# A change to a kernel

A Trainium2 kernel in Tile. Each change is traced through the code before it is run; then its result is given, and at the end why.

## The inputs

From the reference program:

~~~python
D_MODEL = 1024
BATCH = 1
SEQ = 256
DEPTH = 2
GRID_W = 64
CTX_LEN = 256
HEAD_DIM = 64
A_Q_HEADS = 6
A_KV_HEADS = 2
B_HEADS = 6
C_GROUPS = 4
C_WIDTH = C_GROUPS * HEAD_DIM
A_Q_W = A_Q_HEADS * HEAD_DIM
A_KV_W = A_KV_HEADS * HEAD_DIM
B_W = B_HEADS * HEAD_DIM
Q_W = A_Q_W + B_W
KV_W = 2 * A_KV_W + 2 * B_W
MIX_W = A_Q_W + B_W + C_WIDTH
PROJ_W = Q_W + KV_W + 3 * C_WIDTH
PROJ_SPLIT = (A_Q_W, Q_W, Q_W + KV_W, Q_W + KV_W + C_WIDTH, Q_W + KV_W + 2 * C_WIDTH)
KV_SPLIT = (A_KV_W, 2 * A_KV_W, 2 * A_KV_W + B_W)
Q_BLOCK = 128
WIN_R = 8
WIN_C = 16
ROPE_FREQS = HEAD_DIM // 4
ROPE_THETA = 10000.0
CONV_W = 3
FFN_DIM = 2816
N_MOD = 9
EPS = 1e-6
SSD_D_INNER = D_MODEL
SSD_HEADDIM = 64
SSD_HEADS = SSD_D_INNER // SSD_HEADDIM
SSD_GROUPS = 2
SSD_STATE = 128
SSD_CONV = 5
SSD_CHUNK = 128
MLSTM_D = D_MODEL
MLSTM_HEADS = 8
MLSTM_HEADDIM = MLSTM_D // MLSTM_HEADS
MLSTM_CHUNK = 128
GLA_HEADS = 4
GLA_DK = D_MODEL // 2
GLA_DV = D_MODEL
GLA_RANK = 16
GLA_TAU = 16.0
def setup_inputs(seed=0):
    out = dict(first_inputs(seed))
    for name, value in second_inputs(seed + 1).items():
        if name != "x":
            out[name + "_2"] = value
    return out
def setup_inputs(seed=0):
    import zlib
    import numpy as np
    out = dict(_drawn_inputs(seed))
    spreads = {}
    factors = {'qk_g': 7.938, 'rpb': 8.0, 'ab_ig_bias_2': 8.0}
    for name, (base, spread) in spreads.items():
        noise = np.random.default_rng([zlib.crc32(name.encode()), seed]).standard_normal(out[name].shape)
        drawn = base * np.exp(spread * noise) if base else spread * noise
        out[name] = jnp.asarray(drawn.astype(out[name].dtype))
    for name, factor in factors.items():
        out[name] = (out[name] * factor).astype(out[name].dtype)
    return out
~~~

## The kernel

This version passes the check below. Parts that the changes do not touch are left out, as marked.

~~~python
from contextlib import nullcontext
import concourse.bass as bass
from concourse import mybir
F32 = mybir.dt.float32
F32R = mybir.dt.float32r
ALU = mybir.AluOpType
ACTF = mybir.ActivationFunctionType
AXX = mybir.AxisListType.X
NFF = 22
NEG = -1.0e30
VEC = {}
_n = 0
# ... lines 13 to 22 left out
for _name, _w in (("id", 128), ("blk", 2), ("one", 1)):
# ... lines 24 to 40 left out
for _name, _w in (("gf", 128), ("gbk", 128), ("rs", 256), ("w2", 512)):
# ... lines 42 to 44 left out
TPB = 8
ADA = []
for _k in range(3):
    for _c in range(8):
        ADA += [_k * 24 + _c, _k * 24 + 8 + _c]
    ADA += [_k * 24 + 16 + _c for _c in range(8)]
class Weights:
    def __init__(self, B, src, nblocks):
        self.B, self.src, self.nb = B, src, nblocks
# ... lines 54 to 61 left out
    def _dma(self):
        nc = self.B.nc
        if self.dma_at < self.nb:
            with self.B.tc.high_priority():
                r = self.B.wraw.tile([128, TPB * 128], F32, tag="raw", name="raw")
                nc.sync.dma_start(out=r, in_=self.src[self.dma_at])
            self.raws[self.dma_at] = r
            self.dma_at += 1
    def _split(self, urgent=True):
        nc = self.B.nc
        b = self.split_at
        if b < self.nb:
            while self.dma_at <= b:
                self._dma()
            r = self.raws.pop(b)
            with self.B.tc.high_priority() if urgent else nullcontext():
                eng = nc.gpsimd if self.aside > 0 else nc.vector
                self.aside = max(0, self.aside - 1)
                b0, b1, pool = self.side
                w = 512 if b0 <= b < b1 else TPB * 128
                self.parts[b] = []
                for o in range(0, TPB * 128, w):
                    if w == 512:
                        hi, lo = self.B.parts(pool, 512, "ck", "ws")
# ... lines 86 to 88 left out
                    nc.scalar.activation(out=hi, in_=r[:, o:o + w], func=ACTF.Copy)
# ... lines 90 to 95 left out
            self.held = False
            self.aside = self.B.ASIDE
            while self.split_at <= min((self.pos - 1) // TPB + self.B.LOOK, self.nb - 1):
                self._split(False)
    def take(self, n=1):
        b, i = divmod(self.pos, TPB)
        assert i + n <= TPB
        if i == 0:
            while self.split_at <= min(b if self.held else b + self.B.LOOK, self.nb - 1):
                self._split()
            self.parts.pop(b - 1, None)
        self.pos += n
        hi, lo, j = self.parts[b][i]
        return hi[:, j * 128:(j + n) * 128], lo[:, j * 128:(j + n) * 128]
    def to(self, b):
        while self.split_at < min(b, self.nb):
# ... lines 112 to 117 stand in the diff
    def __init__(self, tc, A, nblocks, stop=None):
        self.tc, self.nc, self.A = tc, tc.nc, A
        self.nblocks = nblocks
        self.stop = stop
        self.evn = 0
        self.rn = {}
    def v(self, name, i=0, n=1):
        o = VEC[name][0] + i
        return self.vec[:, o:o + n]
    def mm3(self, ps, w, x, first, last):
        mm = self.nc.tensor.matmul
        mm(ps, w[0], x[0], start=first, stop=False)
        mm(ps, w[0], x[1], start=False, stop=False)
        mm(ps, w[1], x[0], start=False, stop=last)
    def mm3t(self, ps, x, w, first, last):
        mm = self.nc.tensor.matmul
        mm(ps, x[0], w[0], start=first, stop=False)
        mm(ps, x[0], w[1], start=False, stop=False)
        mm(ps, x[1], w[0], start=False, stop=last)
    def psum(self, name="mm"):
        return self.ps.tile([128, 512], F32, tag="mm", name=name)
    def psmall(self, name="sm"):
        return self.ps.tile([128, 512], F32, tag="sm", bufs=self.SMB, name=name)
    def act(self, out, in_, func=ACTF.Copy, **kw):
        self.nc.scalar.activation(out=out, in_=in_, func=func, **kw)
    def tt(self, out, a, b, op):
        self.nc.vector.tensor_tensor(out=out, in0=a, in1=b, op=op)
# ... lines 145 to 148 left out
    def ts(self, out, a, s1, s2, op0, op1=None):
        if op1 is None:
            self.nc.vector.tensor_scalar(out=out, in0=a, scalar1=s1, scalar2=None, op0=op0)
        else:
            self.nc.vector.tensor_scalar(out=out, in0=a, scalar1=s1, scalar2=s2, op0=op0, op1=op1)
    def cp(self, out, in_):
        self.nc.vector.tensor_copy(out=out, in_=in_)
    def parts(self, pool, w, tag, name, bufs=None):
        kw = {} if bufs is None else {"bufs": bufs}
        return (pool.tile([128, w], F32R, tag=tag, name=name + "h", **kw),
                pool.tile([128, w], F32R, tag=tag, name=name + "l", **kw))
    def split(self, pool, src, w, tag, name, bufs=None, hi="act", lo="dve"):
        p = self.parts(pool, w, tag, name, bufs)
        if hi == "act":
            self.act(p[0], src)
        else:
            self.cp(p[0], src)
        (self.tt if lo == "dve" else self.gt)(p[1], src, p[0].bitcast(F32), ALU.subtract)
        return p
    def evac(self, out, in_):
        self.evn += 1
        if self.evn % 2:
            self.act(out, in_)
        else:
            self.cp(out, in_)
    def rstd(self, src, n, shape, bias=None):
        t = self.sml.tile(shape, F32, tag="rs%d" % shape[1], bufs=4, name="rs")
        self.act(t, src, ACTF.Sqrt, scale=1.0 / n, bias=self.eps[:shape[0], :] if bias is None else bias)
        self.nc.vector.reciprocal(t, t)
        return t
    def preload(self, func, dep):
        t = self.sml.tile([128, 1], F32, tag="pl", name="pl")
        self.act(t, dep, func, scale=0.0, bias=self.eps)
    def sq(self, src, accum):
        j = self.tmp.tile([128, 512], F32, tag="jk", bufs=1, name="jk")
        w = src.shape[-1]
        self.act(j[:, :w], src, ACTF.Square, accum_out=accum)
    def rms_rows(self, halves, ss=None):
        if ss is None:
            ss = self.sml.tile([128, 2], F32, tag="ss2", bufs=8, name="ss")
            for i in range(2):
                self.sq(halves[i], ss[:, i:i + 1])
        b = self.sml.tile([128, 1], F32, tag="bi", bufs=8, name="bi")
        self.ts(b, ss[:, 0:1], 1.0 / 1024, 1e-6, ALU.mult, ALU.add)
        return self.rstd(ss[:, 1:2], 1024.0, [128, 1], bias=b)
    def wide(self, pool, name, bufs):
        if self.wp is not None:
            return self.wp.tile([128, 512], F32, tag="wd", bufs=4, name=name)
        return pool.tile([128, 512], F32, tag="ck", name=name)
# ... lines 198 to 200 left out
    def pre(self, pool, T, A, shift, by_half=False, need=None):
        nc = self.nc
        nt = T // 128
        hn = {}
        us = {}
        for ss in ((0,), (1,)) if by_half else (tuple(range(T // 256)),):
            for t in range(2 * ss[0], 2 * ss[-1] + 2):
                h = self.ht(t)
                r = self.rn.pop(t) if t in self.rn else self.rms_rows((h[:, 0:512], h[:, 512:1024]))
                hn[t] = [pool.tile([128, 512], F32, tag="hn", bufs=4, name="hn") if by_half else
                         self.wide(pool, "hn", 2 * nt) for i in range(2)]
# ... lines 212 to 214 left out
            for c in range(8):
# ... lines 216 to 233 left out
                self.cp(us[c][0][:, o], x[:, o])
                self.tt(us[c][1][:, o], x[:, o], us[c][0][:, o].bitcast(F32), ALU.subtract)
                yield us[c], o
    def pre1(self, pool, l, k, T, by_half=False, need=None):
        return self.pre(pool, T, lambda c, s: self.Am[l][:, k, c, s:s + 1],
                        lambda c, s: self.mod[l][:, k * 24 + c, s:s + 1], by_half, need)
    def pre2(self, pool, l, k):
        return self.pre(pool, 256, lambda c, s: self.v("ng2", (l * 4 + k) * 8 + c), None)
    def gain_rows(self, G, i):
        cols, ns = G
        g = self.tmp.tile([128, 2, 512], F32, tag="G", bufs=1, name="G")
        for s in range(ns):
            p = self.psmall("gr")
            for c in range(4):
                self.nc.tensor.transpose(p[:, c * 128:(c + 1) * 128],
                                         cols(i * 4 + c, s).to_broadcast([128, 128]), self.ident)
            self.evac(g[:, s, :], p)
        return g
    def gain1(self, l, k, T):
        return lambda c, s: self.Gm[l][:, k, c, s:s + 1], T // 256
    def gain2(self, l, k):
        return lambda c, s: self.v("ng2", (l * 4 + k) * 8 + c), 1
    def out_tile(self, pool, p, g, t, i, yg, ss):
        y = self.wide(pool, "yg", 8) if i == 0 else self.tmp.tile([128, 512], F32, tag="y2", bufs=2, name="y2")
        self.act(y, p, ACTF.Square, accum_out=ss[t][:, i:i + 1])
        self.tt(y, p, g[:, t // 2, :], ALU.mult)
        yg[t, i] = y
    def out_rest(self, yg, ss, t):
        r = self.rms_rows(None, ss[t])
        h = self.ht(t)
        for i in range(2):
            o = slice(i * 512, (i + 1) * 512)
            self.stt(h[:, o], yg[t, i], r, h[:, o], ALU.mult, ALU.add)
        self.rn[t] = self.rms_rows((h[:, 0:512], h[:, 512:1024]))
    def out_half(self, pool, ps, xs, i, G, yg, ss, first=0, tail=4):
        n = len(xs)
        m = tail * i
        for k in range(n - m):
            w = self.W.take(4)
            for t, p in enumerate(ps):
                self.mm3t(p, self.tok(xs[k], t), w, first + k == 0, k == n - 1)
        g = self.gain_rows(G, i)
        if i == 1:
            ws = [self.W.take(4) for _ in range(m - 2)]
# ... lines 278 to 280 left out
            ws += [self.W.take(4) for _ in range(2)]
        for t, p in enumerate(ps):
            if i == 1:
                for k in range(m):
                    self.mm3t(p, self.tok(xs[n - m + k], t), ws[k], first + n - m + k == 0, k == m - 1)
# ... lines 286 to 288 left out
    def new_ss(self, nt):
        return [self.sml.tile([128, 2], F32, tag="ssy", bufs=8, name="ssy") for _ in range(nt)]
    def tok(self, x, t):
        return (x[0][:, t * 128:(t + 1) * 128], x[1][:, t * 128:(t + 1) * 128])
    def out(self, pool, xs, T, G):
        nt = T // 128
        yg, ss = {}, self.new_ss(nt)
        tail = 4
        if pool is self.p1 and nt == 4:
            tail = 8
            end = self.W.pos // TPB + len(xs)
            self.W.side = (end - 4, end, pool)
        for i in range(2):
            self.out_half(pool, [self.psum("po") for _ in range(nt)], xs, i, G, yg, ss, 0, tail)
    def group(self, us, n, T, halves=False):
        ps = [self.psum("gp") for _ in range(n)]
        u, ws = [], []
        for m, (x, o) in enumerate(us):
# ... lines 307 to 309 left out
            if m < 8:
                if halves:
                    self.W.held = True
                u.append(x)
                ws.append([self.W.take() for _ in range(n)])
            for p, w in zip(ps, ws[c]):
                self.mm3(p[:, o], w, (x[0][:, o], x[1][:, o]), c == 0, c == 7)
        return ps, u
    def proj(self, u, T):
        p = self.psum("pj")
        for c in range(8):
            self.mm3(p[:, :T], self.W.take(), (u[c][0][:, :T], u[c][1][:, :T]), c == 0, c == 7)
        return p
    def proj_tm(self, u, nt):
        ps = [self.psum("tm") for _ in range(nt)]
        for c, x in enumerate(u):
            w = self.W.take(4)
# ... lines 327 to 333 stand in the diff
                return
# ... lines 335 to 367 stand in the diff
            if r == 0:
                self.ts(self.Am[l][:, kk, c, :], m[:, 1, :], 1.0, self.v("ng", (l * 6 + 2 * kk) * 8 + c), ALU.add,
                        ALU.mult)
            else:
                self.stt(self.Gm[l][:, kk, c:c + 2, :], m, 0.5 if kk != 1 else 1.0,
# ... lines 373 to 385 stand in the diff
                t = self.tmp.tile([128, 512], F32, tag="t", bufs=2, name="sg")
# ... lines 387 to 394 stand in the diff
            self.out(pool, s, T, G)
    def acst(self, name):
        o, w = ACST[name]
        return self.ac[:, o:o + w]
    def mcst(self, name):
        o, w = MCST[name]
        return self.mc[:, o:o + w]
    def gcst(self, name):
        o, w = GCST[name]
        return self.gc[:, o:o + w]
    def scores(self, pool, q, kz, t, bias):
# ... lines 406 to 438 stand in the diff
        nt = Tq // 128
        pool = self.p1
        if True:
            g8 = self.sml.tile([128, 1], F32, tag="g8", name="g8")
            self.ts(g8, self.v("qkg", 2 * l), 0.125, None, ALU.mult)
            kz = [[pool.tile([128, 512], F32, tag="ck", name="kz") for a in range(2)]
                  for i in range(3)]
            for i in range(3):
                for a in range(2):
                    nc.gpsimd.memset(kz[i][a][64 - 64 * a:128 - 64 * a, :], 0.0)
            gps, u = self.group(self.pre1(pool, l, 1, 512, True), 3, 512, True)
            for j in range(2):
                for a in range(2):
                    self.evac(kz[1 + j][a][64 * a:64 * a + 64, :], gps[1 + j][64 * a:64 * a + 64, :])
            self.ada(gap)
            vt = []
            for p in self.proj_tm(u, 4):
# ... lines 456 to 484 stand in the diff
            def half(T):
# ... lines 486 to 492 stand in the diff
                bt = [pool.tile([128, 384], F32, tag="ck", name="bt") for _ in range(2)]
                for a in range(2):
                    nc.scalar.dma_start(out=bt[a], in_=self.A["bias"][l, j, :, a])
                kb = kz[1 + j % 2]
                if j == 2:
                    p = yield from half(512)
                    for a in range(2):
                        self.evac(kb[a][64 * a:64 * a + 64, :], p[64 * a:64 * a + 64, :])
                    yield
                p = yield from half(Tq)
                qb = pool.tile([128, 512], F32, tag="ck", name="qb")
                self.act(qb[:, :Tq], p[:, :Tq], scale=0.125)
                heads[j] = qb, kb, bt
                yield
            def conv(j):
                p = yield from half(Tq)
                cx = pool.tile([128, 512], F32, tag="ck", name="cx")
                self.act(cx[:, :Tq], p[:, :Tq])
                yield
                p = yield from half(Tq)
                z = pool.tile([128, 512], F32, tag="ck", name="cz")
                self.tt(z[:, :Tq], cx[:, :Tq], p[:, :Tq], ALU.mult)
                wv = lambda i: self.v("cw", (l * 3 + i) * 2 + j)
                self.ts(cx[:, :Tq], z[:, :Tq], wv(1), None, ALU.mult)
                for o in range(0, Tq, 256):
                    self.stt(cx[:, o + 1:o + 256], z[:, o:o + 255], wv(0), cx[:, o + 1:o + 256], ALU.mult, ALU.add)
                    self.stt(cx[:, o:o + 255], z[:, o + 1:o + 256], wv(2), cx[:, o:o + 255], ALU.mult, ALU.add)
                yield
                p = yield from half(Tq)
                self.tt(cx[:, :Tq], cx[:, :Tq], p[:, :Tq], ALU.mult)
                oc.append(self.split(pool, cx[:, :Tq], Tq, "ck", "oc"))
                yield
            def all_of():
                yield from second(0)
                yield from second(1)
                yield from conv(0)
                yield from conv(1)
                while 0 not in done:
                    yield
                yield from second(2)
            others = all_of()
# ... lines 534 to 549 stand in the diff
                self.tt(t[:, 256:], p[:, :256], self.acst("sin"), ALU.mult)
                tt = self.tt if j < 2 else self.gt
                tt(t[:, :256], x[:, :256], self.acst("cos"), ALU.mult)
                tt(x[:, :256], t[:, :256], t[:, 256:], ALU.add)
# ... lines 554 to 572 stand in the diff
                        while j - 3 not in heads:
# ... lines 574 to 589 stand in the diff
            G = self.gain1(l, 1, Tq)
            self.out(pool, oh, Tq, G)
    def ffn2(self, l):
        with self.tc.tile_pool(name=f"f2_{l}", bufs=60) as pool:
            ps, u = self.group(self.pre2(pool, l, 2), 4, 256)
            s = []
            for m in range(NFF):
                cs = []
                for b in range(2):
                    p = ps[2 * m + b] if m < 2 else self.proj(u, 256)
                    c = pool.tile([128, 256], F32, tag="cv", bufs=6, name="cv")
                    ch = b * NFF + m
                    wv = lambda i: self.v("fcw", (l * 3 + i) * 44 + ch)
                    self.act(c, p[:, :256], ACTF.Identity, scale=wv(1), bias=self.v("fcb", l * 44 + ch))
                    self.stt(c[:, 1:], p[:, 0:255], wv(0), c[:, 1:], ALU.mult, ALU.add)
                    self.stt(c[:, 0:255], p[:, 1:256], wv(2), c[:, 0:255], ALU.mult, ALU.add)
                    cs.append(c)
                self.act(cs[0], cs[0], ACTF.Gelu_apprx_tanh)
                self.tt(cs[0], cs[0], cs[1], ALU.mult)
                s.append(self.split(pool, cs[0], 256, "ck", "s"))
            self.preload(ACTF.Sqrt, s[-1][0][:, 0:1].bitcast(F32))
            G = self.gain2(l, 3)
            self.out(pool, s, 256, G)
    def to_features(self, pool, tms, gain, c, out, nb):
        nc = self.nc
        p = self.psmall("tf")
        for t in range(2):
            nc.tensor.transpose(p[:, t * 128:(t + 1) * 128], tms[t], self.ident)
        x = self.tmp.tile([128, 512], F32, tag="t", bufs=2, name="tfx")
        self.act(x[:, :256], p[:, :256], scale=self.v(gain, c))
        out.append(self.split(pool, x[:, :256], 256, "ck", "mx", hi="dve"))
    def decay(self, pool, X, Y, mask):
        nc = self.nc
        p = self.psmall("dc")
        for i in range(4):
            nc.tensor.transpose(p[:, i * 128:(i + 1) * 128], X[:, i:i + 1].to_broadcast([128, 128]), self.ident)
        e = pool.tile([128, 4, 128], F32, tag="dec", bufs=6, name="dec")
        for i in range(4):
            self.stt(e[:, i, :], p[:, i * 128:(i + 1) * 128], Y[:, i:i + 1], mask, ALU.add, ALU.min)
        self.act(e, e, ACTF.Exp)
        return e
    def log1p_exp(self, x, shape):
        t = [self.sml.tile(shape, F32, tag="lp%d" % i, bufs=1, name="lp") for i in range(3)]
        self.stt(t[0], x, -1.0, x, ALU.mult, ALU.min)
        self.act(t[0], t[0], ACTF.Exp)
        self.ts(t[1], t[0], 1.0, None, ALU.add)
        self.act(t[2], t[1], ACTF.Ln)
        self.stt(t[1], t[1], -1.0, t[0], ALU.add, ALU.subtract)
        self.tt(t[2], t[2], t[1], ALU.subtract)
        return t[2]
    def mixer0(self):
        nc, tc = self.nc, self.tc
        MUL, ADD, SUB, MIN, MAX = ALU.mult, ALU.add, ALU.subtract, ALU.min, ALU.max
        with tc.tile_pool(name="mx0", bufs=1) as sp, tc.tile_pool(name="mck", bufs=32) as ck:
            self.wp = ck
            self.mc = sp.tile([128, NMCST], F32, name="mc")
            nc.scalar.dma_start(out=self.mc, in_=self.A["mcst"])
            small = lambda shape, name: sp.tile(shape, F32, tag=name, name=name)
            gps, u = self.group(self.pre2(ck, 0, 0), 4, 256)
            pd = self.psum("pd")
            w = [self.W.take() for _ in range(8)]
            G = small([128, 2, 64], "G")
# ... lines 652 to 655 left out
            self.tt(G, pd[:, :128].rearrange("p (t c) -> p t c", t=2),
                    self.v("r64", 0, 64).unsqueeze(1).to_broadcast([128, 2, 64]), ADD)
            X = small([128, 2, 48], "Xg")
            self.cp(X[:, :, 0:32], G[:, :, 0:32])
            self.cp(X[:, :, 32:48], G[:, :, 48:64])
# ... lines 661 to 664 left out
            self.ts(ldt.rearrange("p a b c -> p (a b c)"), dt.rearrange("p a b -> p (a b)"), 1e-37, None, MAX)
            self.act(ldt, ldt, ACTF.Ln)
            av = small([128, 32], "av")
            self.act(av, self.v("alog", 0, 32), ACTF.Exp)
# ... lines 669 to 674 left out
            pc = self.psmall("pc")
# ... lines 676 to 680 left out
            self.cp(cum.rearrange("p a b c -> p (a b c)"), pc[:, :96])
# ... lines 682 to 922 left out
                    s = self.tmp.tile([128, 512], F32, tag="jk", bufs=1, name="sqm")
# ... lines 924 to 932 left out
            po = {}
# ... lines 934 to 955 left out
            C1.append(sp.tile([128, 2, 8, 129], F32, tag="xc", name="C1"))
# ... lines 957 to 992 left out
    def mixer1(self):
        nc, tc = self.nc, self.tc
        MUL, ADD, SUB, MIN, MAX = ALU.mult, ALU.add, ALU.subtract, ALU.min, ALU.max
        with tc.tile_pool(name="mx1", bufs=1) as pool, tc.tile_pool(name="gck", bufs=32) as ck:
# ... lines 997 to 999 left out
            gps, u = self.group(self.pre2(ck, 1, 0), 4, 256)
# ... lines 1001 to 1027 left out
                    nc.vector.tensor_tensor_scan(view(x), self.gcst("rs"), view(e), 0.0, MUL, ADD)
# ... lines 1029 to 1080 left out
            def outs(h):
                for t in range(2):
                    p = self.psmall("go")
                    vt = vv[t][:, h * 256:(h + 1) * 256]
# ... lines 1085 to 1110 left out
            def norm(hh):
                r = self.rstd(ss[:, 4 * hh:4 * hh + 4], 256.0, [128, 4])
                self.ts(r, r, 0.5, None, MUL)
                for h in (2 * hh, 2 * hh + 1):
                    for t in range(2):
                        ov = oo[t][:, h * 256:(h + 1) * 256]
                        i = 2 * (h % 2) + t
                        self.stt(ov, ov, r[:, i:i + 1], sr[t][:, h * 256:(h + 1) * 256], MUL, MUL)
            def to_mix(hh):
                for c in range(4 * hh, 4 * hh + 4):
                    self.to_features(ck, [oo[t][:, c * 128:(c + 1) * 128] for t in range(2)], "cn", c, mix, 16)
            po = {}
            def w_out():
                for k in range(4):
                    for i in range(2):
                        w = self.W.take(4)
                        for t in range(2):
                            self.mm3t(po[t, i], self.tok(mix[k], t), w, k == 0, False)
                        yield
            wo = w_out()
            def more(n):
                for _ in range(n):
                    next(wo, None)
            pr_qk(0, gps[1:3])
            cumulate()
            pr_qk(1, (gps[3], None))
# ... lines 1137 to 1148 left out
            for _ in outs(0):
# ... lines 1150 to 1154 left out
            for _ in outs(1):
# ... lines 1156 to 1162 left out
            norm(0)
# ... lines 1164 to 1167 left out
            for t in range(2):
                for i in range(2):
                    po[t, i] = self.psum("po")
            for h in (2, 3):
                for _ in outs(h):
                    more(1)
            norm(1)
# ... lines 1175 to 1178 left out
            for i in range(2):
                self.out_half(pool, [po[0, i], po[1, i]], mix[4:], i, Gr, yg, ss2, 4)
        self.wp = None
    def run(self):
        nc, tc, A = self.nc, self.tc, self.A
        from contextlib import ExitStack
        with ExitStack() as es:
            ent = lambda **k: es.enter_context(tc.tile_pool(**k))
            const = ent(name="const", bufs=1)
            self.sml = ent(name="sml", bufs=2)
            self.wraw = ent(name="wraw", bufs=3)
            self.wsp = ent(name="wsp", bufs=3)
            self.tmp = ent(name="tmp", bufs=2)
            self.ps = ent(name="ps", bufs=self.MMB, space=bass.MemoryType.PSUM)
# ... lines 1193 to 1195 left out
            nc.scalar.dma_start(out=self.vec, in_=A["vec"])
            nc.scalar.dma_start(out=self.hl, in_=A["x"][:, 0:2])
            nc.scalar.dma_start(out=self.cst, in_=A["cst"])
            self.ident = self.cst[:, 0:128]
            self.blk = self.cst[:, 128:130]
            self.eps = const.tile([128, 1], F32, name="eps")
            nc.vector.memset(self.eps, 1e-6)
            self.hcw = const.tile([128, 72], F32, name="hcw")
            o = VEC["acw"][0]
            self.ts(self.hcw, self.vec[:, o:o + 72], 0.5, None, ALU.mult)
            self.W = Weights(self, A["w"], self.nblocks)
            with ExitStack() as e1:
                b1 = e1.enter_context(tc.tile_pool(name="b1", bufs=1))
                self.hc = b1.tile([128, 2, 1024], F32, name="hc")
                nc.scalar.dma_start(out=self.hc, in_=A["x"][:, 2:4])
                self.mod = [b1.tile([128, 72, 2], F32, name=f"mod{l}") for l in range(2)]
                self.Am = [b1.tile([128, 3, 8, 2], F32, name=f"Am{l}") for l in range(2)]
                self.Gm = [b1.tile([128, 3, 8, 2], F32, name=f"Gm{l}") for l in range(2)]
                self.cT = b1.tile([128, 8, 32], F32, name="cT")
# ... lines 1215 to 1235 stand in the diff
            if self.stop == "m0":
                return self.dump()
            self.ffn2(0)
            self.mixer1()
            if self.stop == "m1":
                return self.dump()
            self.ffn2(1)
            self.dump()
    def dump(self):
        for t in range(2):
            self.nc.sync.dma_start(out=self.A["out"][:, t], in_=self.hl[:, t])
def weight_tiles(np, I):
    out = []
    r = np.arange
    def tile(W, k, cols):
        out.append(W[k * 128:(k + 1) * 128, cols])
# ... lines 1252 to 1258 left out
    def mov(W, cols, ks=None):
        for k in range(W.shape[0] // 128) if ks is None else ks:
# ... lines 1261 to 1265 left out
    def ffn(wi, wo, n=4):
        F = wi.shape[1] // 2
        cols = [o + m * 128 + r(128) for m in range(F // 128) for o in (0, F)]
        group(wi, cols[:n])
        for c in cols[n:]:
            stat(wi, c)
        halves(wo)
    for l in range(2):
        ffn(I["ffn_wi"][l, 0], I["ffn_wo"][l, 0], 4 if l == 0 else 3)
        W = I["w_in"][l]
# ... lines 1276 to 1280 left out
        for j in (0, 1, None, 2):
            if j is None:
# ... lines 1283 to 1291 left out
        halves(I["w_o"][l][rows])
        ffn(I["ffn_wi"][l, 1], I["ffn_wo"][l, 1], 3 if l == 0 else 4)
    W = I["ab_w_in_2"][0]
# ... lines 1295 to 1306 left out
    W = I["ab_w_out_2"][0]
    mov(W, r(1024), range(12))
    halves(W, range(12, 16))
    ffn(I["ffn_w_up_2"][0], I["ffn_w_down_2"][0])
    W = I["c_w_in_2"][0]
# ... lines 1312 to 1316 left out
    mov(W, 1024 + r(512))
    for o in order[5:]:
        stat(W, o + r(128))
    for j in (2, 1, 3):
        mov(W, 1024 + j * 512 + r(512))
    W = I["c_w_out_2"][0]
    mov(W, r(1024), range(4))
    halves(W, range(4, 8))
    ffn(I["ffn_w_up_2"][1], I["ffn_w_down_2"][1])
    return out
def host_arrays(np, I):
    I = {k: np.asarray(v) for k, v in I.items()}
    f32 = np.float32
    tiles = weight_tiles(np, I)
    nb = -(-len(tiles) // TPB)
    w = np.zeros((nb, 128, TPB, 128), f32)
# ... lines 1333 to 1340 stand in the diff
    rep = lambda a: np.broadcast_to(np.asarray(a).reshape(1, -1), (128, np.asarray(a).size))
    V = {
        "ng": fm(I["norm_g"]), "bada": fm(I["b_ada"]), "cw": fm(I["conv_w"]),
        "qkg": np.concatenate([I["qk_g"].reshape(4, 64).T] * 2, 0),
        "ng2": fm(I["norm_g_2"]), "acw": fm(I["ab_conv_w_2"]), "acb": fm(I["ab_conv_b_2"]),
        "sn": fm(I["ab_ssd_norm_2"]), "mn": fm(I["ab_mlstm_norm_2"]), "gb": fm(I["c_gate_b_2"]),
        "cn": fm(I["c_norm_2"]), "fcw": fm(I["ffn_conv_w_2"]), "fcb": fm(I["ffn_conv_b_2"]),
        "r64": rep(np.concatenate([I["ab_dt_bias_2"].ravel(), I["ab_ig_bias_2"].ravel(), I["ab_fg_bias_2"].ravel()])),
        "alog": rep(I["ab_a_log_2"]), "dsk": rep(I["ab_d_skip_2"]),
        "c2": np.stack([I["c"].reshape(8, 128).T, I["c_ctx"].reshape(8, 128).T], 2).reshape(128, 16),
    }
    vec = np.zeros((128, NVEC), f32)
    for k, (o, n) in VEC.items():
        assert V[k].shape == (128, n), (k, V[k].shape, n)
        vec[:, o:o + n] = V[k]
    A["vec"] = vec
# ... lines 1357 to 1361 left out
    A["cst"] = cst
# ... lines 1363 to 1378 left out
    A["acst"] = ac
# ... lines 1380 to 1383 left out
    bias = np.zeros((2, 2, 64, 6, 6, 64), f32)
    for ri in range(2):
        for m in range(6):
            g = I["rpb"][:, :, (m - 2) - ri + 7][:, :, dc]
            g = np.where(inside, g, f32(NEG))
            bias[:, ri, :, :, m, :] = g.transpose(0, 2, 1, 3)
    A["bias"] = np.ascontiguousarray(bias.reshape(2, 128, 3, 2, 384).transpose(0, 2, 1, 3, 4))
# ... lines 1391 to 1396 left out
    A["mcst"] = mc
# ... lines 1398 to 1402 left out
    for d in range(2):
        gc[32 * d:32 * d + 16, 512:1024] = I["c_gate_w2_2"][0, d]
    A["gcst"] = gc
    return A, nb
def kernel(**inputs):
# ... lines 1408 to 1410 left out
    from concourse.bass_utils import run_bass_kernel_spmd as run
    arrays, nb = host_arrays(np, inputs)
    nc = bacc.Bacc("TRN2", target_bir_lowering=False, num_devices=1)
    A = {k: nc.dram_tensor(f"in_{k}", a.shape, F32, kind="ExternalInput").ap() for k, a in arrays.items()}
    A["out"] = nc.dram_tensor("out_0", (128, 2, 1024), F32, kind="ExternalOutput").ap()
    with tile.TileContext(nc) as tc:
        Builder(tc, A, nb, stop=globals().get("STOP")).run()
    r = run(nc, [{f"in_{k}": a for k, a in arrays.items()}], core_ids=[0])
    o = r.results[0]["out_0"]
    return np.ascontiguousarray(o.transpose(1, 0, 2).reshape(1, 256, 1024))
~~~

## The check

Each version is built for the chip and then run in the instruction-level simulator with its race detector on. The run must end, and the outputs must be finite and agree with the reference within bounds. A version can fail by a data race, a semaphore race, a deadlock, NaN or inf, wrong values, a read of memory that it has not written, or a refusal by the build. The simulator fills memory that was never written with NaN and refuses most reads of bytes that still belong to an earlier tile. Tile gives a tile its slot at its first write; tiles of one tag take their slots in the order in which the code first writes them, while other ready work may be reordered; a deadlock over slots is found when the kernel is built. The race detector takes semaphore waits and drains, with what follows from them, as order. Queue order serves between TensorE's matmuls and transposes, except in the row-tile case below; on another engine it does not order a compute instruction's write after an earlier compute instruction's read, whatever the distance. It also counts as data races, when nothing orders them, two engines on one PSUM bank and 32-partition quadrant, reads included; two matmuls from different row tiles of one tiling mode into one bank and quadrant; and two Pool instructions in which different Q7 cores both read or both write the same 16 partitions, the cores being counted from each operand's start partition. A wait on an engine's compute instruction covers its earlier compute instructions. Most reads of SBUF or PSUM bytes last written under another tensor's name are refused, padding included.

## Change 1, to the kernel above

~~~diff
--- before.py
+++ after.py
@@ -112,6 +112,9 @@
             self._split()
 class Builder:
     LOOK = 2
+    DEEP = 2
+    FILL = [2, 1] * 8 + [1] * 8
+    CUT = (1, 3, 5)
     ASIDE = 2
     MMB = 5
     SMB = 3
@@ -327,7 +330,53 @@
             for t in range(nt):
                 self.mm3t(ps[t], self.tok(x, t), w, c == 0, c == 7)
         return ps
-    def ada(self, n, pool=None):
+    def ada_pe(self, m):
+        nc = self.nc
+        p = self.psmall("adp")
+        src = self.A["wada0"][self.ada_at]
+        if self.ada_at % 2:
+            ws = [self.tmp.tile([128, 512], F32, tag="y2", bufs=2, name="adaw") for _ in range(2)]
+            w = self.tmp.tile([128, 2, 512], F32, tag="G", bufs=1, name="adaw")
+            ws += [w[:, 0], w[:, 1]]
+        else:
+            ws = [self.p1.tile([128, 512], F32, tag="hn", bufs=4, name="adaw") for _ in range(4)]
+        for i in range(0, 8, 2):
+            w = ws[i // 2].rearrange("p (k n) -> p k n", k=2)
+            nc.sync.dma_start(out=w, in_=src[:, i:i + 2])
+            for k in range(2):
+                g = (i + k) % 4
+                nc.tensor.matmul(p[32 * g:32 * g + 32, :256], self.cT[:, i + k, :], w[:, k, :],
+                                 start=i < 4, stop=i >= 4)
+        sb = self.tmp.tile([128, 512], F32, tag="t", bufs=2, name="adsb")
+        self.cp(sb[:, :256], p[:, :256])
+        p2 = self.psmall("adt")
+        for b in range(2):
+            nc.tensor.transpose(p2[:, b * 128:(b + 1) * 128], sb[:, b * 128:(b + 1) * 128], self.ident)
+        nc.vector.tensor_reduce(m, p2[:, :256].rearrange("p (b g s) -> p b s g", b=2, g=4)[:, :, 0:2, :],
+                                axis=AXX, op=ALU.add)
+    def c_rows(self):
+        for i in range(4):
+            p = self.psmall("cb")
+            for k in range(4):
+                self.nc.tensor.transpose(
+                    p[:, k * 128:(k + 1) * 128],
+                    self.cT[:, 4 * (i % 2) + k, i // 2:i // 2 + 1].to_broadcast([128, 128]), self.ident)
+            self.evac(self.cB[:, i // 2, (i % 2) * 512:(i % 2) * 512 + 512], p)
+    def ada_dve(self, m):
+        nc = self.nc
+        q = self.sml.tile([128, 2, 2, 2], F32, tag="adq", name="adq")
+        src = self.A["wada"][self.ada_at - 8]
+        for b in range(2):
+            for i in range(2):
+                w = self.p1.tile([128, 512], F32, tag="hn", bufs=4, name="adaw")
+                nc.sync.dma_start(out=w, in_=src[b, :, i * 512:(i + 1) * 512])
+                for s in range(2):
+                    x = self.adp.tile([128, 512], F32, tag="aj", bufs=1, name="aj")
+                    nc.vector.scalar_tensor_tensor(
+                        out=x, in0=w, scalar=1.0, in1=self.cB[:, s, i * 512:(i + 1) * 512], op0=ALU.mult,
+                        op1=ALU.mult, accum_out=q[:, i, b, s:s + 1])
+        self.tt(m, q[:, 0], q[:, 1], ALU.add)
+    def ada(self, n):
         nc = self.nc
         for _ in range(n):
             if self.ada_at >= 72:
@@ -335,33 +384,10 @@
             l, at = divmod(self.ada_at, 36)
             j = ADA[2 * at]
             dj = ADA[2 * at + 1] - j
-            p = self.psmall("adp")
-            for b in range(2):
-                src = self.A["wada"][2 * self.ada_at + b]
-                if pool is None:
-                    w = self.adp.tile([128, 8, 128], F32, tag="ada", name="adaw")
-                    nc.sync.dma_start(out=w, in_=src)
-                    w = [w[:, k, :] for k in range(8)]
-                else:
-                    w = []
-                    for i in range(2):
-                        x = pool.tile([128, 4, 128], F32, tag="hn", bufs=4, name="adaw")
-                        nc.sync.dma_start(out=x, in_=src[:, 4 * i:4 * i + 4])
-                        w += [x[:, k, :] for k in range(4)]
-                for k in range(8):
-                    g = k % 4
-                    nc.tensor.matmul(p[32 * g:32 * g + 32, b * 128:(b + 1) * 128], self.cT[:, k, :], w[k],
-                                     start=(k < 4), stop=(k >= 4))
+            m = self.mod[l][:, j:j + dj + 1:dj, :]
+            two = lambda name, i, d: self.v(name, i, d + 1)[:, ::d].unsqueeze(2).to_broadcast([128, 2, 2])
+            (self.ada_pe if self.ada_at < 8 else self.ada_dve)(m)
             self.ada_at += 1
-            sb = self.tmp.tile([128, 256], F32, tag="adsb", bufs=2, name="adsb")
-            self.cp(sb, p[:, :256])
-            p2 = self.psmall("adt")
-            for b in range(2):
-                nc.tensor.transpose(p2[:, b * 128:(b + 1) * 128], sb[:, b * 128:(b + 1) * 128], self.ident)
-            m = self.mod[l][:, j:j + dj + 1:dj, :]
-            nc.vector.tensor_reduce(m, p2[:, :256].rearrange("p (b g s) -> p b s g", b=2, g=4)[:, :, 0:2, :],
-                                    axis=AXX, op=ALU.add)
-            two = lambda name, i, d: self.v(name, i, d + 1)[:, ::d].unsqueeze(2).to_broadcast([128, 2, 2])
             self.tt(m, m, two("bada", l * 72 + j, dj), ALU.add)
             i, c = divmod(j, 8)
             kk, r = divmod(i, 3)
@@ -373,13 +399,15 @@
                          two("ng", (l * 6 + 2 * kk + 1) * 8 + c, 1), ALU.mult, ALU.mult)
     def ada_to(self, n):
         self.ada(max(0, n - self.ada_at))
-    def ffn1(self, l, j, T, gap=0, wi=0, end=0, NG=3, need=None):
+    def ffn1(self, l, j, T, end=0, NG=3, need=None):
         k = 2 * j
         pool = self.p1
         if True:
             us = self.pre1(pool, l, k, T, T == 512 and NG == 3, need)
             ps, u = self.group(us, NG, T, T == 512 and NG == 3)
-            self.ada(gap)
+            if self.ada_at == 8:
+                self.c_rows()
+            start = self.ada_at
             s = []
             for m in range(NFF):
                 pg, pu = [ps.pop(0) if ps else self.proj(u, T) for _ in range(2)]
@@ -387,8 +415,7 @@
                 self.act(t[:, :T], pg[:, :T], ACTF.Silu)
                 self.tt(t[:, :T], t[:, :T], pu[:, :T], ALU.mult)
                 s.append(self.split(pool, t[:, :T], T, "ck", "s"))
-                if m % 2 == 0:
-                    self.ada(wi)
+                self.ada_to(start + -(-(end - start) * (m + 1) // NFF))
             self.preload(ACTF.Sqrt, s[-1][0][:, 0:1].bitcast(F32))
             self.ada_to(end)
             G = self.gain1(l, k, T)
@@ -406,33 +433,38 @@
         nc = self.nc
         nk, k0 = (512, 0) if t < 2 else (256, 256)
         r = []
+        sm = self.sml.tile([128, 2], F32, tag="smx", bufs=6, name="smx")
         for a in range(2):
             ps = self.psum("sc")
             nc.tensor.matmul(ps[:, :nk], q[:, t * 128:(t + 1) * 128], kz[a][:, k0:], start=True, stop=True)
             if bias is not None and t < 2:
                 self.tt(ps[:, :256], ps[:, :256], bias[a][:, 256 - 128 * (1 + t):512 - 128 * (1 + t)], ALU.add)
             mx = self.sml.tile([128, 1], F32, tag="mx", bufs=6, name="mx")
-            sm = self.sml.tile([128, 1], F32, tag="smx", bufs=6, name="smx")
             nc.vector.tensor_reduce(mx, ps[:, :nk], axis=AXX, op=ALU.max, negate=True)
             P = pool.tile([128, 512], F32, tag="ck", name="P")
-            self.act(P[:, :nk], ps[:, :nk], ACTF.Exp, bias=mx, accum_out=sm)
-            r.append((P, sm))
-        return r
-    def values(self, pool, r, vt, vc, t, o):
+            self.act(P[:, :nk], ps[:, :nk], ACTF.Exp, bias=mx, accum_out=sm[:, a:a + 1])
+            r.append(P)
+        return r, sm, nk // 128, k0 // 128
+    def values(self, pool, r, vt, vc, o):
         nc = self.nc
-        n, k0 = (4, 0) if t < 2 else (2, 2)
-        for a, (P, sm) in enumerate(r):
-            nc.vector.reciprocal(sm, sm)
+        r, sm, n, k0 = r
+        PT = []
+        for P in r:
             pt = self.psmall("pt")
             for kt in range(n):
                 nc.tensor.transpose(pt[:, kt * 128:(kt + 1) * 128], P[:, kt * 128:(kt + 1) * 128], self.ident)
-            PT = pool.tile([128, 512], F32, tag="ck", name="PT")
-            self.evac(PT[:, :n * 128], pt[:, :n * 128])
-            po = self.psmall("pv")
+            x = pool.tile([128, 512], F32, tag="ck", name="PT")
+            self.evac(x[:, :n * 128], pt[:, :n * 128])
+            PT.append(x)
+        nc.vector.reciprocal(sm, sm)
+        yield
+        po = self.psmall("pv")
+        for a, x in enumerate(PT):
             for kt in range(n):
-                nc.tensor.matmul(po[:, :128], PT[:, kt * 128:(kt + 1) * 128], vt[k0 + kt][:, vc:vc + 128],
-                                 start=kt == 0, stop=kt == n - 1)
-            self.ts(o[:, t * 128 + a * 64:t * 128 + a * 64 + 64], po[:, a * 64:a * 64 + 64], sm, None, ALU.mult)
+                nc.tensor.matmul(po[:, a * 64:a * 64 + 64], x[:, kt * 128:(kt + 1) * 128],
+                                 vt[k0 + kt][:, vc + a * 64:vc + a * 64 + 64], start=kt == 0, stop=kt == n - 1)
+        two = lambda x: x.rearrange("p (a b) -> p a b", a=2)
+        self.tt(two(o), two(po[:, :128]), sm.unsqueeze(2).to_broadcast([128, 2, 64]), ALU.mult)
     def attn(self, l, last, gap, end):
         nc, tc = self.nc, self.tc
         Tq = 256 if last else 512
@@ -456,29 +488,6 @@
                 t = pool.tile([128, 512], F32, tag="ck", name="vt")
                 self.evac(t, p)
                 vt.append(t)
-            qk = []
-            p1 = self.psmall("hs")
-            for j in range(4):
-                T = 512 if j == 0 else Tq
-                p = gps[0] if j == 0 else self.proj(u, T)
-                x = pool.tile([128, 512], F32, tag="ck", name="qk")
-                self.act(x[:, :T], p[:, :T])
-                s = self.tmp.tile([128, 512], F32, tag="jk", bufs=1, name="sqh")
-                self.act(s[:, :T], p[:, :T], ACTF.Square)
-                for t in range(T // 128):
-                    nc.tensor.matmul(p1[:, 8 * j + 2 * t:8 * j + 2 * t + 2], s[:, t * 128:(t + 1) * 128], self.blk,
-                                     start=True, stop=True)
-                qk.append((x, T))
-            if last:
-                r = self.sml.tile([128, 32], F32, tag="rs32", bufs=4, name="rs")
-                self.act(r[:, 0:8], p1[:, 0:8], ACTF.Sqrt, scale=1.0 / 64, bias=self.eps)
-                rv = r[:, 8:32].rearrange("p (j e) -> p j e", e=8)[:, :, 0:4]
-                self.act(rv, p1[:, 8:32].rearrange("p (j e) -> p j e", e=8)[:, :, 0:4], ACTF.Sqrt, scale=1.0 / 64,
-                         bias=self.eps)
-                nc.vector.reciprocal(r[:, 0:8], r[:, 0:8])
-                nc.vector.reciprocal(rv, rv)
-            else:
-                r = self.rstd(p1[:, :32], 64.0, [128, 32])
             heads = {}
             oc = []
             done = set()
@@ -486,7 +495,7 @@
                 p = self.psum("pj")
                 for c in range(8):
                     self.mm3(p[:, :T], self.W.take(), (u[c][0][:, :T], u[c][1][:, :T]), c == 0, c == 7)
-                    if c == 3:
+                    if c in self.CUT:
                         yield
                 return p
             def second(j):
@@ -534,16 +543,32 @@
             def fill(n):
                 for _ in range(n):
                     next(others, None)
-            fill(4)
-            for j, (x, T) in enumerate(qk):
+            qk = []
+            def sums(j):
+                T = 512 if j == 0 else Tq
+                p = gps[0] if j == 0 else self.proj(u, T)
+                x = pool.tile([128, 512], F32, tag="ck", name="qk")
+                self.act(x[:, :T], p[:, :T])
+                s = self.tmp.tile([128, 512], F32, tag="jk", bufs=1, name="sqh")
+                self.act(s[:, :T], p[:, :T], ACTF.Square)
+                n = 2 * (T // 128)
+                p1 = self.psmall("hs")
+                for t in range(T // 128):
+                    nc.tensor.matmul(p1[:, 2 * t:2 * t + 2], s[:, t * 128:(t + 1) * 128], self.blk,
+                                     start=True, stop=True)
+                qk.append((x, T, self.rstd(p1[:, :n], 64.0, [128, n])))
+            def norm(j):
+                x, T, r = qk[j]
                 n = T // 128
                 p2 = self.psmall("hb")
                 rr = self.tmp.tile([128, 512], F32, tag="t", bufs=2, name="rr")
                 self.cp(rr[:, :T].rearrange("p (a b) -> p a b", b=64),
-                        r[:, 8 * j:8 * j + 2 * n].unsqueeze(2).to_broadcast([128, 2 * n, 64]))
+                        r.unsqueeze(2).to_broadcast([128, 2 * n, 64]))
                 for t in range(n):
                     nc.tensor.transpose(p2[:, t * 128:(t + 1) * 128], rr[:, t * 128:(t + 1) * 128], self.ident)
                 self.stt(x[:, :T], x[:, :T], self.v("qkg", 2 * l + 1) if j == 0 else g8, p2[:, :T], ALU.mult, ALU.mult)
+            def rotate(j):
+                x = qk[j][0]
                 p = self.psmall("rot")
                 nc.tensor.matmul(p[:, :256], self.acst("perm"), x[:, :256], start=True, stop=True)
                 t = self.tmp.tile([128, 512], F32, tag="t", bufs=2, name="rt")
@@ -554,19 +579,35 @@
                 if j == 0:
                     for a in range(2):
                         self.act(kz[0][a][64 * a:64 * a + 64, :], x[64 * a:64 * a + 64, :])
+            sums(0)
+            sums(1)
+            norm(0)
+            sums(2)
+            norm(1)
+            rotate(0)
+            sums(3)
+            norm(2)
+            rotate(1)
+            fill(4)
+            norm(3)
+            rotate(2)
+            fill(4)
+            rotate(3)
             oh = []
             def finish(step, r):
                 j, t, vc, o = step
-                self.values(pool, r, vt, vc, t, o)
+                yield from self.values(pool, r, vt, vc, o[:, t * 128:(t + 1) * 128])
                 if t == nt - 1:
                     pf = self.psmall("pf")
                     for i in range(nt):
                         nc.tensor.transpose(pf[:, i * 128:(i + 1) * 128], o[:, i * 128:(i + 1) * 128], self.ident)
                     oh.append(self.split(pool, pf[:, :Tq], Tq, "ck", "o"))
-            before = None
-            for j in range(6):
-                o = pool.tile([128, 512], F32, tag="ck", name="ot")
-                for t in range(nt):
+            before = []
+            for i in range(6 * nt + self.DEEP):
+                if i < 6 * nt:
+                    j, t = divmod(i, nt)
+                    if t == 0:
+                        o = pool.tile([128, 512], F32, tag="ck", name="ot")
                     if j < 3:
                         q, k, bt, vc = qk[1 + j][0], kz[0], None, 0
                     else:
@@ -574,16 +615,20 @@
                             fill(1)
                         q, k, bt = heads[j - 3]
                         vc = 128 + 128 * (j - 3)
-                    s = self.scores(pool, q, k, t, bt)
+                    before.append(finish((j, t, vc, o), self.scores(pool, q, k, t, bt)))
                     if t == nt - 1:
                         done.add(j - 3)
-                    fill(4 // nt)
-                    if (j * nt + t) % 2 == 0 and self.ada_at < end:
-                        self.ada(1)
-                    if before is not None:
-                        finish(*before)
-                    before = (j, t, vc, o), s
-            finish(*before)
+                n = self.FILL[i * 24 // (6 * nt)] * 4 // nt if i < 6 * nt else 0
+                fill(n // 2)
+                if i % 2 == 0 and self.ada_at < end:
+                    self.ada(1)
+                if i >= self.DEEP:
+                    f = before.pop(0)
+                    next(f)
+                    fill(n - n // 2)
+                    next(f, None)
+                else:
+                    fill(n - n // 2)
             fill(99)
             oh = oc + oh
             self.ada_to(end)
@@ -1215,21 +1260,22 @@
                 nc.vector.memset(self.cT, 0.0)
                 cv = self.v("c2", 0, 16).rearrange("p (k s) -> p k s", s=2)
                 self.act(self.cT[:, :, 0:2], cv, ACTF.Silu)
+                self.cB = b1.tile([128, 2, 1024], F32, name="cB")
                 self.ac = b1.tile([128, NACST], F32, name="ac")
                 nc.scalar.dma_start(out=self.ac, in_=A["acst"])
                 self.ada_at = 0
                 self.p1 = e1.enter_context(tc.tile_pool(name="p1", bufs=54))
-                self.adp = e1.enter_context(tc.tile_pool(name="adp", bufs=2))
-                self.ffn1(0, 0, 512, 0, 1, 20, 4, lambda c: self.ada(1, self.p1 if c % 2 else None))
+                self.adp = e1.enter_context(tc.tile_pool(name="adp", bufs=1))
+                self.ffn1(0, 0, 512, 32, 4, lambda c: self.ada(1))
                 if self.stop == "f0":
                     return self.dump()
-                self.attn(0, False, 0, 32)
+                self.attn(0, False, 0, 0)
                 if self.stop == "a0":
                     return self.dump()
-                self.ffn1(0, 1, 512, 4, 1, 50)
-                self.ffn1(1, 0, 512, 4, 1, 65)
-                self.attn(1, True, 4, 72)
-                self.ffn1(1, 1, 256, 0, 0, 72, 4)
+                self.ffn1(0, 1, 512, 52)
+                self.ffn1(1, 0, 512, 72)
+                self.attn(1, True, 0, 72)
+                self.ffn1(1, 1, 256, 72, 4)
             if self.stop == "b1":
                 return self.dump()
             self.mixer0()
@@ -1333,8 +1379,11 @@
     for i, t in enumerate(tiles):
         w[i // TPB, :, i % TPB, :] = t
     A = {"w": w.reshape(nb, 128, TPB * 128)}
+    wa = I["w_ada"].reshape(2, 8, 128, 72, 128)[:, :, :, ADA]
+    A["wada0"] = np.ascontiguousarray(
+        wa[0, :, :, :16].reshape(8, 128, 8, 2, 128).transpose(2, 1, 0, 3, 4)).reshape(8, 128, 8, 256)
     A["wada"] = np.ascontiguousarray(
-        I["w_ada"].reshape(2, 8, 128, 72, 128).transpose(0, 3, 2, 1, 4)[:, ADA]).reshape(144, 128, 8, 128)
+        wa.transpose(0, 3, 4, 1, 2).reshape(72, 2, 128, 1024)[8:])
     fm = lambda a: np.asarray(a).reshape(-1, 128).T
     x = np.concatenate([I["x"][0], I["ctx"][0]], 0)
     A["x"] = np.ascontiguousarray(x.reshape(4, 128, 1024).transpose(1, 0, 2))
~~~

### Trace

1. Hunks in order.
   - Constants DEEP=2, FILL (16+8 = 24 entries), CUT=(1,3,5).
   - New `ada_pe`: psmall, tmp tags `y2`, `G`, `t`, p1 tag `hn`, DRAM `wada0`.
   - New `c_rows`: psmall into `cB`.
   - New `ada_dve`: `adq`, `hn`, `aj`, DRAM `wada`. `ada` dispatches between the two.
   - `ffn1`: `gap`/`wi` go, and ada is spread over the m loop.
   - `scores`/`values`: one `smx` [128,2], one `po` bank for both heads, `values` becomes a generator.
   - `attn`: the qk block becomes `sums`/`norm`/`rotate` (tags `rs8`, `rs4`); the step loop runs two deep.
   - `run`: `cB` 8 KiB, `adp` bufs=1, new call arguments. Host: `wada0`, `wada`.

2. Host layouts. `wa` is (l, k, p, 72, n). `wa[0,:,:,:16]` reshaped (k, p, at, b, n) and transposed (2,1,0,3,4) gives (at, p, k, b, n), so `src[:, i:i+2]` is [128,2,256], the shape of `w`. `wada` is (l, 72, n, k, p) reshaped to (72, 2, 128, 1024), then `[8:]`; row n is an output feature and column k*128+p an input feature. Index `ada_at - 8` runs 0..63, inside 64 rows.

3. `ada_pe` matmuls. i=0: g=0,1 start; i=2: g=2,3 start; i=4: g=0,1 stop; i=6: g=2,3 stop. Could one start wipe another group? Each g writes its own 32-partition quadrant, and the Trainium skill's PSUM page makes the cleared zone bank × written quadrants. All four quadrants of 256 columns are written before `self.cp(sb[:, :256], p[:, :256])`. All use K=128, so there are no differing row tiles. The rows beyond s=0,1 come from the zeroed part of `cT`.

4. Does taking `hn` at even `ada_at`, from c=0, lock against the `hn` tiles of `pre`? The first call is `ffn1(0, 0, 512, 32, 4, ...)`, so `T == 512 and NG == 3` is false and `by_half` is False: `pre` takes `self.wide`, tag `ck` or `wd`. The `hn` tag holds only ada weights there, four slots for four tiles. Odd calls use two `y2` slots and one `G` slot, free until `out`. Later calls with `by_half` place their ada work after `group`, when all four normalised tiles have been transposed.

5. `cB`: who writes it before `ada_dve`? The print of where `need(c)` is called is left out, but each c needs its own `Am` column, giving eight calls and ada_at=8 after `group`; then `c_rows` runs before the m loop. i=0..3 gives s=0,0,1,1 and halves 0,1,0,1, four 128-column transposes each; all 2×1024 columns are written. A transposed broadcast column puts c[n] at column n on every partition, matching `wada`'s k*128+p order.

6. `ada_dve`: 2×2×2 instructions fill all eight entries of `q[:, i, b, s]`. Input `w` is [128,512], `cB` slice [128,512], both SBUF from partition 0, so the quadrant hang does not arise. `q[:,0]+q[:,1]` is [128,2,2] = (b, s), like `m`. Does `accum_out` sum rather than multiply? The Trainium skill does not say for this instruction; the printed code only shows the parameter as a sum on ACTIVATE. Addition is the ordinary reading; some doubt stays.

7. Schedule of ada. ffn1(0,0): 8 + ceil(24(m+1)/22): m=0 → 10, m=10 → 20, m=21 → 32. Attn(0) needs `Am` 12..19 and gate 20..23, present. ffn1(0,1) needs 24..31 at its start, present, and gate 32..35 by its end (52). ffn1(1,0) needs 36..43 at its start and 44..47 at its gain, present. It ends at 72; attn(1) and ffn1(1,1) need nothing new, and `ada_to(0)` gives max(0, negative)=0.

8. Space. Added: `cB` 8192 and `aj` 2048, 10240 bytes. Removed: two `ada` slots of 4096 and two `adsb` of 1024, 10240 bytes. `rs32` (4×128 = 512) goes; `rs8` (4×32), `adq` (2×32), wider `smx` (6×4), and `rs4` (4×16) come to at most 280, less what mixer0 and mixer1 already count of `rs8` and `rs4`. Even with 32-byte padding per slot (`rs8` 128, `rs4` 128, `adq` 64) this does not exceed 512.

9. `sums`/`norm`/`rotate`. p1 columns written: 2·(T/128) = 8 or 4 = n, exactly what `rstd` reads. `rs` tiles: r0 and r1 live, norm(0) frees r0; never over three of one tag. Each norm(j) precedes rotate(j), and rotate(0) fills `kz[0]` before any scores. The take order is sums(1), (2), (3), then `fill`, the same order as before, so weight tiles still match. psmall uses are short, within three banks.

10. `values`. Head 0: kt=0..3 into columns 0..63, start on kt=0. Head 1's start clears the bank's bits; is head 0 lost? Its group is already complete and only bits are cleared, not data. Head 1 writes 64..127, so `po[:, :128]` is fully written. The final multiply has one PSUM input and one SBUF input. `sm` gets both columns from `accum_out=sm[:, a:a + 1]` before `reciprocal(sm, sm)`. t≥2 gives n=2, k0=2, as in the removed code.

11. Step loop, nt=4: i=0,1 append only; i=2 appends, pops step 0; i=24,25 pop steps 22 and 23. Index i*24//24 ≤ 23; nt=2 gives 2i ≤ 22. `o` is bound in the tuple, so a late finish writes its own tile. Three `smx` are live, of six.

12. Fill counts. second(0), second(1): 4 yields each; conv: 12 each; total 32; second(2): 8. Supply is 8 before the loop plus 24 through i=15. done gets 0 at i=15 before its fill, so `kz[1]` is overwritten after head pair 0's scores in code order. At i=20 `while j - 3 not in heads` can advance since 0 is in done. No endless loop.

13. Does depth two overrun `ck`'s 54 slots? Taking u as being there too, around i=11: u 16, kz 6, vt 4, qk 1, heads 6, conv 4, oh 4, ot 1, P 6, PT 2 = 50. At i=17: about 48. Both under 54. mm banks: two scores plus one half, of five. PSUM slots do not cross either, because `fill` takes no psmall while `values` is suspended.

14. Weighing. No certain fault stands. The riskiest new access is `ada_dve` reading `cB` and its accumulated `q`, closed for the write order by `if self.ada_at == 8: self.c_rows()` before the first `ada_to`; the slot count of 50 in 54 comes next. Remaining doubt is over the accumulator's operation and the unseen lines. The forecast is a pass.

Verdict before the run: it passes the check (chance of passing: 85 in 100).

### Result

The version passed the check.

## Why change 1 passed

A near version read memory that it had not written, or went out of bounds:

~~~text
RuntimeError: Attempt to read data for sbuf tensor mod0_88 (id: 12) accessed memory that's uninitialized
~~~

From that version to this one:

~~~diff
--- before.py
+++ after.py
@@ -400,5 +400,5 @@
     def ada_to(self, n):
         self.ada(max(0, n - self.ada_at))
-    def ffn1(self, l, j, T, wi=0, end=0, NG=3, need=None):
+    def ffn1(self, l, j, T, end=0, NG=3, need=None):
         k = 2 * j
         pool = self.p1
@@ -408,4 +408,5 @@
             if self.ada_at == 8:
                 self.c_rows()
+            start = self.ada_at
             s = []
             for m in range(NFF):
@@ -415,6 +416,5 @@
                 self.tt(t[:, :T], t[:, :T], pu[:, :T], ALU.mult)
                 s.append(self.split(pool, t[:, :T], T, "ck", "s"))
-                if self.ada_at < end and (wi > 1 or m % 2 == 0):
-                    self.ada(1)
+                self.ada_to(start + -(-(end - start) * (m + 1) // NFF))
             self.preload(ACTF.Sqrt, s[-1][0][:, 0:1].bitcast(F32))
             self.ada_to(end)
@@ -1267,5 +1267,5 @@
                 self.p1 = e1.enter_context(tc.tile_pool(name="p1", bufs=54))
                 self.adp = e1.enter_context(tc.tile_pool(name="adp", bufs=1))
-                self.ffn1(0, 0, 512, 2, 30, 4, lambda c: self.ada(1))
+                self.ffn1(0, 0, 512, 32, 4, lambda c: self.ada(1))
                 if self.stop == "f0":
                     return self.dump()
@@ -1273,8 +1273,8 @@
                 if self.stop == "a0":
                     return self.dump()
-                self.ffn1(0, 1, 512, 2, 52)
-                self.ffn1(1, 0, 512, 2, 72)
+                self.ffn1(0, 1, 512, 52)
+                self.ffn1(1, 0, 512, 72)
                 self.attn(1, True, 0, 72)
-                self.ffn1(1, 1, 256, 0, 72, 4)
+                self.ffn1(1, 1, 256, 72, 4)
             if self.stop == "b1":
                 return self.dump()
~~~

The easiest place to break is the supply of modulation columns to `ffn1(0, 1, ...)`. By `ADA`, each block takes 8 shift-and-scale steps, then 4 gate steps, so block 2 of layer 0 needs steps 24 to 31 before its `pre1` reads `self.mod[l][:, k * 24 + c, s:s + 1]`. The older kernel reached them through `self.attn(0, False, 0, 32)`. The change makes that `self.attn(0, False, 0, 0)`, so nothing is added there. Now `self.ffn1(0, 0, 512, 32, 4, lambda c: self.ada(1))` must supply all 32, and it does: the `self.ada_to(start + ...)` of m = 21 reaches 32, so its final `self.ada_to(end)` adds nothing.

The near version passed 30. Steps 24 to 29 covered c = 0 to 5. Steps 30 and 31 came only after `group` in `ffn1(0, 1, ...)`, whose `pre1` had already asked for c = 6 and 7, columns 54 and 55 of `mod0`. The message names an uninitialised read of `mod0_88`. It does not name the column, so 54 is the likely first one. The deciding rule is the checker's refusal of never-written bytes, shown by the message. The count comes from the code. Spreading the steps evenly was not the cure, since both versions end at their `end`.

On a chip. No chip run of this version is shown, and a pass in the simulator leaves that open.

The trace in hindsight. The forecast was right. Step 7 decided it: "ffn1(0,1) needs 24..31 at its start, present", with 8 + 24 = 32 steps done by m = 21, exactly the margin the near version lacked by two. Step 14 ranked `cB` and the slot count as riskiest instead of this boundary. The pass settles step 6's doubt that `accum_out` sums, as far as the simulator goes. It also shows that 54 slots suffice, since the build found no deadlock, but it does not confirm step 13's count of 50. Step 5 rested on left-out lines for the eight `need(c)` calls, and step 6 on the ordinary reading of the accumulator.

To carry over. When a change moves incremental producer steps from one stage to another, list for each consumer the highest step it reads before its own stage adds more, and compare it with the count reached by every earlier stage's end argument.
